# A change to a kernel

A Trainium2 kernel in raw Bass. Each change is traced through the code before it is run; then its result is given, and at the end why.

## The inputs

From the reference program:

~~~python
D_MODEL = 1024
BATCH = 1
SEQ = 512
DEPTH = 2
N_MIXERS = 2
N_MLA_LAYERS = (DEPTH + N_MIXERS - 1) // N_MIXERS
N_RNN_LAYERS = DEPTH // N_MIXERS
N_HEADS = 16
Q_LORA = 384
KV_LORA = 256
QK_NOPE = 64
QK_ROPE = 32
QK_HEAD = QK_NOPE + QK_ROPE
V_HEAD = 64
ROPE_THETA = 10000.0
Q_BLOCK = 128
D_RNN = D_MODEL
RNN_BLOCKS = 4
RNN_BW = D_RNN // RNN_BLOCKS
CONV_W = 4
LRU_C = 8.0
N_EXPERTS = 32
N_GROUPS = 8
EXPERTS_PER_GROUP = N_EXPERTS // N_GROUPS
TOP_K = 2
D_EXPERT = 512
MOE_BLOCK = 128
EPS = 1e-6
kernel_name = "hybrid_mla_rglru_grouped_moe_adaln"
~~~

The reference program's inputs, by name, type and shape:

~~~text
x: float32 [1, 512, 1024]
c: float32 [1, 1024]
positions: int32 [1, 512]
norm_mix: float32 [2, 1024]
norm_ffn: float32 [2, 1024]
w_ada: float32 [2, 1024, 6144]
b_ada: float32 [2, 6144]
mla_w_in: float32 [1, 1024, 672]
mla_q_a_norm: float32 [1, 384]
mla_kv_a_norm: float32 [1, 256]
mla_w_q_b: float32 [1, 384, 1536]
mla_w_kv_b: float32 [1, 256, 2048]
mla_q_norm: float32 [1, 96]
mla_k_norm: float32 [1, 96]
mla_w_o: float32 [1, 1024, 1024]
rnn_w_in: float32 [1, 1024, 2048]
rnn_conv_w: float32 [1, 4, 1024]
rnn_conv_b: float32 [1, 1024]
rnn_lam_f: float32 [1, 1024]
rnn_w_rf: float32 [1, 4, 256, 256]
rnn_b_rf: float32 [1, 1024]
rnn_w_if: float32 [1, 4, 256, 256]
rnn_b_if: float32 [1, 1024]
rnn_lam_b: float32 [1, 1024]
rnn_w_rb: float32 [1, 4, 256, 256]
rnn_b_rb: float32 [1, 1024]
rnn_w_ib: float32 [1, 4, 256, 256]
rnn_b_ib: float32 [1, 1024]
rnn_w_o: float32 [1, 1024, 1024]
w_router: float32 [1024, 32]
router_bias: float32 [32]
moe_w_gu: float32 [2, 32, 1024, 1024]
moe_w_dn: float32 [2, 32, 512, 1024]
~~~

## The kernel

This version passes the check below. Parts that the changes do not touch are left out, as marked.

~~~python
from contextlib import ExitStack
import numpy as np
import concourse.bass as bass
from concourse import mybir
P = 128
F32 = mybir.dt.float32
I32 = mybir.dt.int32
ALU = mybir.AluOpType
ACT = mybir.ActivationFunctionType
AX = mybir.AxisListType
D = 1024
SEQ = 512
KT = D // P
TT = SEQ // P
HALF = 512
# ... lines 16 to 37 left out
ROWS = 32
TILES = P // ROWS
QD = D // TILES
# ... lines 41 to 43 left out
FIXED = 4
CAP = [2, 2, 2, 2, 5, 4, 3, 3, 3] + [2] * (HEAVY - TRIPLE) + [1] * (NE - HEAVY)
FAR_STEP = 8
OVCOL = 85
NCOL = OVCOL + MAX_EXTRA
def column(o, j):
    return o + NE * min(j, 2) + FAR_STEP * max(j - 2, 0)
RUN = ([0, 1, 2, 3, 20, 9, 21, 8, 22, 10, 23, 7, 24, 11, 25, 5, 26, 12, 27, 4, 6]
       + list(range(13, HEAVY)) + [28, 29, 30, 31])
BLOCKS = [(o, j) for o in RUN for j in range(CAP[o])]
NB = len(BLOCKS)
NU = NB // TILES
assert sorted(RUN) == list(range(NE)) and NB == NU * TILES == sum(CAP)
assert max(column(o, j) for o, j in BLOCKS) < OVCOL
# ... lines 58 to 62 left out
PLACE = {_o: _n for _n, _o in enumerate(ORDER)}
RING = 3
IN_SLOT = [len(range(_s, NE, RING)) for _s in range(RING)]
# ... lines 66 to 78 stand in the diff
assert MORE_PLACE % RING == 0 and LAST[ORDER[MORE_PLACE]] <= MORE_BLOCK < BLOCKS.index((ORDER[MORE_PLACE + RING], 0))
VROW = {}
# ... lines 81 to 88 left out
STAGES = {}
OWNER = []
BANK = []
def _stage(name, owners, banks=None):
    STAGES[name] = len(OWNER)
    for n, owner in enumerate(owners):
        BANK.append(len(OWNER) % 8 if banks is None else banks[n])
        OWNER.append(owner)
# ... lines 97 to 106 left out
            _stage(f"tile{l}_{n - 4}", "AD", [2 * (n - 4), 2 * (n - 4) + 1])
# ... lines 108 to 122 left out
_stage("kv", "A" * 16, [0, 1, 2, 3, 4, 5, 6, 7, 2, 3, 4, 5, 6, 7, 6, 7])
_stage("gate0", "DDDD", [2, 3, 4, 5])
# ... lines 125 to 134 stand in the diff
for _b in range(NBLK):
    _stage(f"gate_r{_b}", "AA")
    if _b < NBLK - 1:
        _stage(f"xb{_b + 1}", "DD")
# ... lines 139 to 148 stand in the diff
def evacuated(g):
    who = OWNER[g]
    return who, sum(1 for o in OWNER[:g + 1] if o == who)
def trunk(nc, x, c, positions, norm_mix, norm_ffn, w_ada, b_ada, mla_w_in, mla_q_a_norm, mla_kv_a_norm,
# ... lines 153 to 156 left out
    with ctx:
        def sb(name, shape, dt=F32):
            return ctx.enter_context(nc.sbuf_tensor(name, shape, dt))
        def sem(name):
            return ctx.enter_context(nc.semaphore(name))
        ps = ctx.enter_context(nc.psum_tensor("ps", [P, 8, HALF], F32))
# ... lines 163 to 168 left out
        arena = sb("arena", [P, 18944])
        x_tok = sb("x_tok", [P, TT, D])
        gate_bc = sb("gate_bc", [P, 2, D])
        ident = sb("ident", [P, P])
        ones = sb("ones", [P, P])
        before = sb("before", [P, P])
# ... lines 175 to 186 left out
        scale_col = sb("scale_col", [P, 4, KT])
        shift_col = sb("shift_col", [P, 4, KT])
        ss = sb("ss", [P, TT])
        std = sb("std", [P, TT])
        rstd = sb("rstd", [P, TT])
# ... lines 192 to 197 left out
        up_e = sb("up_e", [P, TT, NE])
# ... lines 199 to 204 stand in the diff
        rs_small = sb("rs_small", [P, 6, TT])
        wtab = sb("wtab", [P, NCOL])
        tok_idx = sb("tok_idx", [P, NCOL], I32)
        order_i = sb("order_i", [P, 1], I32)
        idx_in = sb("idx_in", [P, 1], I32)
# ... lines 210 to 213 left out
        xn_dram = nc.dram_tensor("xn_dram", [SEQ, D], F32)
        cond_dram = nc.dram_tensor("cond_dram", [2 * 6, HALF], F32)
        xn_dram, cond_dram = xn_dram.ap(), cond_dram.ap()
        def view(t, off, *dims):
            n = 1
            for d in dims:
                n *= d
            v = t[:, off:off + n]
            if len(dims) == 2:
                v = v.rearrange("p (a b) -> p a b", a=dims[0])
            elif len(dims) == 3:
                v = v.rearrange("p (a b c) -> p a b c", a=dims[0], b=dims[1])
            assert len(dims) < 4
            return v
# ... lines 228 to 297 left out
        rt = [view(arena, 12800, TT, NE), view(arena, 12928, TT, NE), view(mla_small, 0, TT, NE),
# ... lines 299 to 305 stand in the diff
        ahead = view(arena, 15360, NE, NE)
# ... lines 307 to 313 left out
        slot_i = mla_small[:, 2 * NCOL:3 * NCOL].bitcast(I32)
# ... lines 315 to 317 left out
        acc1_first, acc1_next, acc1_last = view(ring_gu0, 0, 3 * D), view(ring_gu0, 6144, 2 * D), view(arena, 11264, D)
# ... lines 319 to 334 stand in the diff
        S = {}
        for name in (
# ... lines 337 to 340 left out
                "w_o_in", "angle_ready", "trig_ready", "lat_stat", "lat_scaled", "sq_ready", "sq_used", "qk_var",
# ... lines 342 to 349 stand in the diff
                "y_ready", "lam_abs", "lam_exp"):
            S[name] = ctx.enter_context(nc.semaphore(name))
        OV = [{n: ctx.enter_context(nc.semaphore(f"more{l}_{n}")) for n in (
# ... lines 353 to 355 left out
        def bank(g):
            return ps[:, BANK[g], :]
        def chunk(u, k):
            return slice(k, D, KT) if u else slice(k * P, (k + 1) * P)
        def counts(value):
            return not (isinstance(value, int) and value <= 0)
        def emptied(g):
            who, n = evacuated(g)
            return S["a_free" if who == "A" else "d_free"], n
        def last_of(name, count):
# ... lines 366 to 373 stand in the diff
                n[0] += 1
                ins.then_inc(S[name], 1)
                eng.wait_ge(S[name], n[0])
# ... lines 377 to 385 left out
        GU = [view(ring_gu1, 0, KT, D), view(ring_gu0, 0, KT, D), view(arena, 0, KT, D)]
# ... lines 387 to 395 left out
        def landed(place, l):
            return (place // RING + 1 + IN_SLOT[place % RING] * l) * 16
        def gu_landed(place, l):
# ... lines 399 to 408 stand in the diff
            return moe_w_gu[l, e].rearrange("(p k) n -> p (k n)", k=KT)
# ... lines 410 to 412 left out
        def _(sp):
            def load_ada(n):
                ch, hf = divmod(n, 2)
# ... lines 416 to 537 left out
        def _(pool):
# ... lines 539 to 554 left out
            iota(row_id[:, :], [[0, TILES], [1, ROWS]], 0, 0)
# ... lines 556 to 561 stand in the diff
                then(g.memset(inv_freq[:, n:n + 1], float(np.float32(10000.0 ** (-n / RH)))))
# ... lines 563 to 590 left out
            for l in range(2):
# ... lines 592 to 600 left out
                        pool.sem_inc(S["gelu_ready"], 1)
# ... lines 602 to 635 stand in the diff
            pe.wait_ge(S["pool_const"], 1)
# ... lines 637 to 639 left out
            tr(bank(g)[:, 0:NVROW], vrows[:, :], ident[0:NVROW, 0:NVROW]).then_inc(S["unit"], 1)
# ... lines 641 to 697 left out
                    tile_logits(l, TT - 2).then_inc(S["unit"], 1)
                    tile_transposed(l, TT - 1)
                    fold_logits(l, 0, range(TT - 1))
                    tile_logits(l, TT - 1).then_inc(S["unit"], 1)
# ... lines 702 to 883 left out
            for l in range(2):
# ... lines 885 to 944 left out
                mm(later, before[:, :], chosen[:, 1:TT, :], start=True, stop=False)
# ... lines 946 to 974 stand in the diff
# ... lines 975 to 981 left out
# ... lines 982 to 996 stand in the diff
                        for s_ in range(TILES):
                            last = mm(ps[s_ * ROWS:(s_ + 1) * ROWS, pb, 0:2 * QF].rearrange("p (a b) -> p a b", a=2),
                                      rows[:, k, :], pair[:, :, s_, :], start=(k == 0), stop=(k == KT - 1))
                    return last
# ... lines 1001 to 1006 left out
                def block_down(n):
                    o, j = BLOCKS[n]
                    place = PLACE[o]
# ... lines 1010 to 1019 stand in the diff
                        for q in range(TILES):
                            part = slice(q * ROWS, (q + 1) * ROWS)
# ... lines 1022 to 1038 left out
                def more_blocks():
                    o = OV[l]
                    pe.wait_ge(S["more_ready"], l + 1)
                    n_more = pe.value_load(more_i[0:1, 31:32], min_val=0, max_val=MAX_EXTRA)
# ... lines 1043 to 1055 stand in the diff
                                for half in range(2):
                                    for i in (2 * half, 2 * half + 1):
                                        last = to_tokens(4, i % 2, i, [(more_hot, more_yo)])
                                    last.then_inc(o["combined"], 1)
                                    pe.wait_ge(o["added"], u * 2 + half + 1)
                    pe.sem_inc(S["more_pe"], 1)
                pe.sem_inc(OV[l]["dn_done"], 1)
# ... lines 1063 to 1069 stand in the diff
                        pe.wait_ge(S["combine_added"], 4 * NPAIR * l + 2 * (n - TILES))
# ... lines 1071 to 1100 stand in the diff
                        combine(p, half)
# ... lines 1102 to 1113 left out
        def _(act):
# ... lines 1115 to 1274 left out
            for l in range(2):
# ... lines 1276 to 1328 left out
                    for part, g in mine(f"tile{l}_{i}", 2, "A"):
# ... lines 1330 to 1350 left out
                if l == 0:
# ... lines 1352 to 1354 left out
                    act.wait_ge(S["a_free"], evacuated(STAGES["cond1"] + 2)[1])
                    by_tile = cond_dram.rearrange("(n s) c -> s n c", s=TILES)
                    for s_ in range(TILES):
                        act.dma_start(by_tile[s_:s_ + 1], cond_rows[s_ * ROWS:s_ * ROWS + 1, :, :]
# ... lines 1359 to 1381 stand in the diff
                    act.dma_start(shift_col[:, 3, :], chunk_of(3).rearrange("(p k) -> p k", k=KT)).then_inc(S["cond_in"], 16)
                    act.dma_start(scale_col[:, 3, :], chunk_of(4).rearrange("(p k) -> p k", k=KT)).then_inc(S["cond_in"], 16)
                    act.dma_start(gate_bc[:, 0, :], chunk_of(2).partition_broadcast(P)).then_inc(S["cond_in"], 16)
# ... lines 1385 to 1391 left out
                def more_blocks():
                    o = OV[l]
                    act.wait_ge(S["more_ready"], l + 1)
                    act.wait_ge(S["dn_done"], base + MORE_BLOCK + 1)
                    n_more = act.value_load(more_i[0:1, 31:32], min_val=0, max_val=MAX_EXTRA)
                    with act.Fori(0, 2) as group:
                        with act.If(n_more > group * GROUP):
# ... lines 1399 to 1405 stand in the diff
                                A(hsil[:, 0, :], ps[:, 2, 0:QF], ACT.Silu).then_inc(o["sil"], 1)
# ... lines 1407 to 1424 stand in the diff
            v = nc.vector
            def ada_half(n):
                ch, hf = divmod(n, 2)
# ... lines 1428 to 1431 left out
                for k in range(4):
                    w = ada_buf(n)[:, k, :]
                    ck = c_act[:, 4 * hf + k:4 * hf + k + 1]
                    if hf == 0 and k == 0:
                        ins = v.tensor_scalar(acc, w, ck, None, ALU.mult)
# ... lines 1437 to 1470 left out
                v.tensor_copy(dst[:, :], bank(g)[:, 0:width]).then_inc(S["d_free"], 1)
# ... lines 1472 to 1504 left out
                v.tensor_copy(lat[:, i, HALF:LAT], bank(g)[:, 0:LAT - HALF]).then_inc(S["d_free"], 1)
# ... lines 1506 to 1611 left out
                    v.tensor_copy(gate_bc[:, 0, n * HALF:(n + 1) * HALF], bank(g)).then_inc(S["d_free"], 1)
# ... lines 1613 to 1707 left out
                (_, g), = mine(f"tile{l}_{i}", 2, "D")
                dve.wait_ge(S["unit"], g + 1)
                v.tensor_copy(xT[:, i % 2, HALF:2 * HALF], bank(g)).then_inc(S["d_free"], 1)
# ... lines 1711 to 1723 left out
                v.tensor_copy(lgT[:, (TT - 1) * P:SEQ], bank(g)[:, (TT - 1) * P:SEQ]).then_inc(S["d_free"], 1)
# ... lines 1725 to 1745 left out
            for l in range(2):
                if l == 1:
# ... lines 1748 to 1764 left out
                            v.tensor_copy(xb_pad[:, m, 2:2 + SEQ], bank(g)).then_inc(S["d_free"], 1)
# ... lines 1766 to 1781 left out
                    for b in range(NBLK):
# ... lines 1783 to 1798 left out
                        for dr in range(2):
# ... lines 1800 to 1806 left out
                            for m in range(2):
                                n = 2 * dr + m
                                rev = slice(None, None, -1) if dr else slice(None)
                                ins = v.tensor_tensor_scan(rc_s[:, n, rev], r_s[:, n, rev], i_s[:, n, rev], 0.0,
# ... lines 1811 to 1821 left out
# ... lines 1822 to 1835 stand in the diff
                    dve.wait_ge(S["dn_done"], base + n + 1)
                    v.scalar_tensor_tensor(out=yo[:, n % 4, :], in0=ps[:, dn_bank(n), 0:QD], scalar=wtab[:, col:col + 1],
                                           in1=gate_bc[:, 1, l * QD:(l + 1) * QD], op0=ALU.mult, op1=ALU.mult
                                           ).then_inc(S["yo_ready"], 1)
                def hmid_out(n):
                    dve.wait_ge(S["sil_ready"], base + n + 1)
                    v.tensor_tensor(hmid[:, n % 2, :], hsil[:, n % 2, :], ps[:, gu_bank(n), QF:2 * QF], ALU.mult
                                    ).then_inc(S["hmid_ready"], 1)
                    if base + n >= 2:
                        dve.wait_ge(S["dn_done"], base + n - 1)
                    dve.wait_ge(S["hmid_ready"], base + n + 1)
                    v.transpose(hmidT[:, n % 2, :], hmid[:, n % 2, :].rearrange("p (f k) -> p k f", k=FT)
                                ).then_inc(S["hmidT_ready"], 1)
# ... lines 1849 to 1886 left out
# ... lines 1887 to 1899 stand in the diff
                                            op0=ALU.mult, op1=ALU.add))
                v.tensor_copy(cnt, bank(g)[:, 0:NE]).then_inc(S["d_free"], 1)
# ... lines 1902 to 1905 left out
                v.scalar_tensor_tensor(out=flat(row_at), in0=flat(blk), scalar=-float(ROWS),
# ... lines 1907 to 1931 stand in the diff
# ... lines 1932 to 1935 left out
# ... lines 1936 to 1941 stand in the diff
# ... lines 1942 to 1944 left out
# ... lines 1945 to 1950 stand in the diff
                row8, col8, sc8, wt8, den = (pick8[:, n, :] for n in range(5))
                then(v.tensor_tensor(sel, both, by_choice(row_at), ALU.mult))
# ... lines 1953 to 1959 stand in the diff
                then(v.reciprocal(den[:, 0:TT], den[:, 0:TT]))
                for k in range(2):
                    ins = v.tensor_tensor(wt8[:, k * TT:(k + 1) * TT], sc8[:, k * TT:(k + 1) * TT], den[:, 0:TT], ALU.mult)
                then(ins)
                def hots(ns):
                    for n in ns:
                        v.tensor_scalar(hot_row[:, n, :], row_id[:, :], row8[:, n:n + 1], None, ALU.is_equal)
                        v.tensor_scalar(hot_col[:, n, 0:NCOL], col_id[:, 0:NCOL], col8[:, n:n + 1], val[:, n:n + 1],
                                        ALU.is_equal, ALU.mult)
# ... lines 1969 to 1978 stand in the diff
                v.tensor_copy(wtab[:, :], bank(gs_)[:, NCOL:2 * NCOL])
                then(v.tensor_scalar(empty, bank(gs_)[:, 0:NCOL], 0.0, float(SKIP), ALU.is_equal, ALU.mult))
                v.scalar_tensor_tensor(out=slot, in0=bank(gs_)[:, 0:NCOL], scalar=-1.0, in1=empty, op0=ALU.add,
# ... lines 1982 to 1990 stand in the diff
# ... lines 1991 to 1997 left out
                    v.tensor_copy(more_i[:, 31:32], cum[0:1, NE - 1:NE]).then_inc(S["more_ready"], 1)
# ... lines 1999 to 2004 left out
                def more_blocks():
                    o = OV[l]
                    dve.wait_ge(S["more_ready"], l + 1)
                    n_more = dve.value_load(more_i[0:1, 31:32], min_val=0, max_val=MAX_EXTRA)
# ... lines 2009 to 2014 stand in the diff
                                dve.wait_ge(o["hmid"], ub + 1)
                                v.transpose(hmidT[:, 0, :], hmid[:, 0, :].rearrange("p (f k) -> p k f", k=FT)
                                            ).then_inc(o["hmidT"], 1)
                                dve.wait_ge(o["dn_done"], ub + 2)
# ... lines 2019 to 2034 left out
                        tile_added(4, i % 2, i).then_inc(S["combine_added"], 1)
                def tokens_hot(n):
                    c_ = column(*BLOCKS[n])
                    v.tensor_scalar(tok_hot[n % 4], col_id[:, :], tok_f[:, c_:c_ + 1], None, ALU.is_equal
                                    ).then_inc(S["tok_hot_ready"], 1)
                for n in range(NB):
                    if n == MORE_BLOCK + 1:
                        down_out(n - 1)
# ... lines 2043 to 2055 stand in the diff
                        added(NPAIR - 2, 1)
# ... lines 2057 to 2060 left out
                    if n not in (0, TILES, MORE_BLOCK + 1, NB - 1):
# ... lines 2062 to 2071 stand in the diff
                    dve.wait_ge(S["unit"], STAGES[f"last{l}"] + 2 * (i + 1))
                    tile_added(4 * ((i + 1) % 2), 0, i).then_inc(S["combine_added"], 1)
                    dve.wait_ge(S["combine_added"], 4 * NPAIR * l + 4 * (NPAIR - 1) + i + 1)
# ... lines 2075 to 2078 left out
                dve.sem_inc(S["d_free"], 8)
# ... lines 2080 to 2102 left out
~~~

## The check

Each version is built for the chip and then run in the instruction-level simulator with its race detector on. The run must end, and the outputs must be finite and agree with the reference within bounds. A version can fail by a data race, a semaphore race, a deadlock, NaN or inf, wrong values, a read of memory that it has not written, or a refusal by the build. The simulator fills memory that was never written with NaN and refuses most reads of bytes that still belong to an earlier tile.

## Change 1, to the kernel above

~~~diff
--- before.py
+++ after.py
@@ -66,13 +66,13 @@
 LAST = {_o: max(n for n, b in enumerate(BLOCKS) if b[0] == _o) for _o in ORDER}
 NPAIR = NB // 2
 EARLY = TILES
+NPICK = 2 * FIXED
 COMBINED = {n: [((n - TILES) // 2, n % 2)] for n in range(TILES, NB - 4)}
 COMBINED[NB - 4] = [(NPAIR - 4, 0)]
 COMBINED[NB - 3] = [(NPAIR - 4, 1), (NPAIR - 3, 0)]
 COMBINED[NB - 2] = [(NPAIR - 3, 1)]
 MORE_PLACE = 12
 MORE_UNIT = 5
-MORE_SET = MORE_UNIT % 2
 MORE_BLOCK = TILES * MORE_UNIT + TILES - 1
 assert [PLACE[BLOCKS[n][0]] for n in (NB - 2, NB - 1)] == [NE - 2, NE - 1] and (NE - 2) % RING == 0
 assert sum(COMBINED.values(), []) == [(p, h) for p in range(NPAIR - 2) for h in range(2)]
@@ -125,10 +125,7 @@
 _project_and_route(0)
 _stage("cond1", "AAA", [3, 4, 5])
 _stage("rank0", "DD", [6, 7])
-_stage("picks0_0", "AD", [2, 3])
-_stage("picks0_1", "A", [4])
 _stage("slots0", "D", [4])
-_stage("picks0_2", "A", [7])
 _stage("last0", "D" * 8, range(8))
 _stage("norm2", "AD" * 4)
 _stage("xb0", "DD")
@@ -139,10 +136,7 @@
     _stage(f"rg{_b}", "A" * 8)
 _project_and_route(1)
 _stage("rank1", "DD", [6, 7])
-_stage("picks1_0", "AD", [2, 3])
-_stage("picks1_1", "A", [4])
 _stage("slots1", "D", [4])
-_stage("picks1_2", "A", [7])
 _stage("last1", "D" * 8, range(8))
 def before_in_bank(g):
     return max((n for n in range(g) if BANK[n] == BANK[g]), default=-1)
@@ -199,6 +193,7 @@
         down_g = sb("down_g", [P, TT, NG])
         keyadd = sb("keyadd", [P, NE])
         pidx = sb("pidx", [P, 1])
+        pquart = sb("pquart", [P, 1])
         row_id = sb("row_id", [P, P])
         col_id = sb("col_id", [P, SEQ])
         val = sb("val", [P, 2 * TT])
@@ -299,7 +294,6 @@
               view(mla_small, 128, TT, NE), view(arena, 13056, TT, NE), view(arena, 13184, TT, NE),
               view(mla_small, 256, TT, NE), view(mla_small, 384, TT, NE), view(mla_big, 0, TT, NE)]
         picked_hot = [view(arena, 12288, TT, P), view(gate_bc[:, 0, :], HALF, TT, P)]
-        picked_rows = [arena[:, 13312:13312 + D], gate_bc[:, 0, :]]
         chosen = view(arena, 16640, TT, NE)
         chosen_sums = view(arena, 16640, TT, TT * NE)
         keys = view(arena, 16800, TT, FIXED)
@@ -319,16 +313,18 @@
         acc1 = [acc1_first[:, n * D:(n + 1) * D] for n in range(3)] + [acc1_next[:, n * D:(n + 1) * D] for n in range(2)]
         acc1 = acc1 + [acc1_last]
         xn_moe = view(arena, 12288, TT, D)
-        xg = view(arena, 12288, D)
-        xgT = view(arena, 14336, 2, KT, P)
+        xg = view(arena, 12288, 4, QD)
+        xgT = view(arena, 14336, 4, KT, ROWS)
         yo = view(arena, 16384, 4, QD)
         hsil = view(arena, 17408, 2, QF)
         hmid = view(arena, 17664, 2, QF)
         hmidT = view(arena, 17920, 2, P)
         tok_f = view(mla_big, TT * NE, NCOL)
-        tok_hot = [view(arena, 13312, SEQ), view(arena, 13824, SEQ), gate_bc[:, 1, HALF:D], view(arena, 18176, SEQ)]
-        more_yo = view(arena, 18688, QD)
-        more_hot = gate_bc[:, 0, 0:HALF]
+        tok_hot = [view(arena, 13312, SEQ), view(arena, 13824, SEQ), gate_bc[:, 1, HALF:D], view(arena, 15360, SEQ)]
+        more_hot = view(arena, 15872, SEQ)
+        more_yo = view(arena, 18176, QD)
+        more_xg = view(arena, 18432, QD)
+        more_xgT = view(arena, 18688, KT, ROWS)
         lam_c = sb("lam_c", [P, 2, KT])
         lam_m2 = view(lam_t.rearrange("p a b -> p (a b)"), 0, 2, KT)
         first_s = sb("first_s", [P, 4])
@@ -342,8 +338,8 @@
                 "qk_std", "rope_done", "qkn_ready", "qkT_made", "qT_ready", "kT_ready", "s_ready", "nmax_ready",
                 "p_ready", "spread_done", "spread_out", "pT_made", "pT_a", "pT_d", "pv_done", "rrec_ready", "o_done", "router_in",
                 "scores_ready", "route_ready", "pre_ready", "picks_ready", "std_ready", "mix_std", "mix_rstd", "mix_a", "mix_d", "cond_saved", "cond_in", "chosen_ready", "order_ready", "hot_ready", "xn_saved0", "xn_saved1", "xn_saved2", "xn_saved3",
-                "slots_ready", "more_ready", "gathered", "tok_hot_ready", "combined", "combine_added",
-                "gu_in0", "gu_in1", "gu_in2", "dn_in0", "dn_in1", "dn_in2", "gu_done", "dn_done", "xT_made",
+                "slots_ready", "more_ready", "gathered0", "gathered1", "gathered2", "gathered3", "tok_hot_ready", "combined", "combine_added",
+                "gu_in0", "gu_in1", "gu_in2", "dn_in0", "dn_in1", "dn_in2", "gu_done", "dn_done", "picked", "rows_turned",
                 "xT_a", "xT_d", "sil_ready", "hmid_ready", "hmidT_ready", "yo_ready", "stage_in0", "stage_in1",
                 "stage_in2", "stage_used", "acc1_zero", "acc1_bias", "out_done",
                 "wx_in", "wg_in", "wr_in", "xc_ready", "gz_ready", "gs_ready", "gelu_ready", "t_ready", "p_ready1", "rc_ready", "st_ready",
@@ -366,8 +362,6 @@
             return {OWNER[g]: g for g in range(STAGES[name], STAGES[name] + count)}.values()
         def mine(name, count, who):
             return [(n, STAGES[name] + n) for n in range(count) if OWNER[STAGES[name] + n] == who]
-        def picked_bank(l, t, hf):
-            return STAGES[f"picks{l}_{t + hf}"] if t else STAGES[f"picks{l}_0"] + hf
         def in_order(eng, name):
             n = [0]
             def then(ins):
@@ -399,10 +393,11 @@
             return landed(place, l) + (16 * (FT + l) if place % RING == RING - 1 else 0)
         def dn_landed(place, l):
             return landed(place, l) + (16 * (FT - 1) if place % RING == 0 else 0)
+        xn_quarters = xn_dram.rearrange("t (s d) -> (t s) d", s=TILES)
         def gu_bank(n):
-            return 5 if n < EARLY and n % 2 else 2
+            return (5 if n < EARLY else 0) if n % 2 else 2
         def dn_bank(n):
-            return 6 if n < EARLY and n % 2 else 3
+            return (6 if n < EARLY else 1) if n % 2 else 3
         def gone(place, l):
             return NB * l + LAST[ORDER[place]] + 1
         def gu_rows(l, e):
@@ -556,6 +551,8 @@
             iota(col_id[:, :], [[1, SEQ]], 0, 0)
             iota(pidx[:, :], [[0, 1]], 0, 1)
             iota(keyadd[:, :], [[-1, NE]], NE - 1, 0)
+            for q in range(TILES):
+                then(g.memset(pquart[q * ROWS:(q + 1) * ROWS, :], float(q)))
             for e in range(FIXED):
                 then(g.memset(keyadd[:, e:e + 1], float(32768 << (FIXED - 1 - e))))
             for n in range(RH):
@@ -602,34 +599,34 @@
                 for i in range(TT):
                     pool.wait_ge(S[f"xn_saved{i}"], 16 * (l + 1))
                 pool.wait_ge(S["slots_ready"], l + 1)
-                def gather(t):
-                    pool.wait_ge(S["xT_made"], NU * l + (1 if t == 2 else t))
-                    for q in range(TILES):
-                        col = column(*BLOCKS[TILES * t + q])
-                        part = slice(q * ROWS, (q + 1) * ROWS)
-                        g.indirect_dma_start(xg[part, :], None, xn_dram,
-                                             bass.IndirectOffsetOnAxis(ap=tok_idx[0:ROWS, col:col + 1], axis=0),
-                                             bounds_check=SEQ - 1, oob_is_err=False).then_inc(S["gathered"], 16)
-                for t in range(2, MORE_UNIT + 2):
-                    gather(t)
+                def gather(n):
+                    col = column(*BLOCKS[n])
+                    if n < NPICK + 4:
+                        pool.wait_ge(S["picked"], NPICK * (l + 1))
+                    else:
+                        pool.wait_ge(S["rows_turned"], NB * l + n - 3)
+                    g.indirect_dma_start(xg[:, n % 4, :], None, xn_quarters,
+                                         bass.IndirectOffsetOnAxis(ap=tok_idx[:, col:col + 1], axis=0),
+                                         bounds_check=TILES * SEQ - 1, oob_is_err=False).then_inc(S[f"gathered{n % 4}"], 16)
+                for n in range(NPICK, MORE_BLOCK + 1):
+                    gather(n)
                 o = OV[l]
                 pool.wait_ge(S["more_ready"], l + 1)
-                pool.wait_ge(S["xT_made"], NU * l + MORE_UNIT + 2)
                 n_more = pool.value_load(more_i[0:1, 31:32], min_val=0, max_val=MAX_EXTRA)
                 with pool.Fori(0, 2) as group:
                     with pool.If(n_more > group * GROUP):
                         with pool.Fori(group * GROUP, group * (MAX_EXTRA - GROUP) + GROUP) as u:
-                            g.tensor_copy(idx_in[0:ROWS, :], tok_idx[0:ROWS, bass.ds(u + OVCOL, 1)]).then_inc(o["idx"], 1)
+                            g.tensor_copy(idx_in[:, :], tok_idx[:, bass.ds(u + OVCOL, 1)]).then_inc(o["idx"], 1)
                             pool.wait_ge(o["idx"], u + 1)
                             pool.sem_inc(S["pool_step"], 1)
-                            g.indirect_dma_start(xg[0:ROWS, :], None, xn_dram,
-                                                 bass.IndirectOffsetOnAxis(ap=idx_in[0:ROWS, :], axis=0),
-                                                 bounds_check=SEQ - 1, oob_is_err=False).then_inc(o["gathered"], 16)
+                            g.indirect_dma_start(more_xg, None, xn_quarters,
+                                                 bass.IndirectOffsetOnAxis(ap=idx_in[:, :], axis=0),
+                                                 bounds_check=TILES * SEQ - 1, oob_is_err=False).then_inc(o["gathered"], 16)
                             pool.wait_ge(o["gathered"], u * 16 + 16)
                             pool.wait_ge(o["xT_made"], u + 1)
                             pool.sem_inc(S["pool_step"], 1)
-                for t in range(MORE_UNIT + 2, NU):
-                    gather(t)
+                for n in range(MORE_BLOCK + 1, NB):
+                    gather(n)
         @block.tensor
         def _(pe):
             mm, tr = nc.tensor.matmul, nc.tensor.transpose
@@ -946,29 +943,22 @@
                 pe.wait_ge(S["pre_ready"], l + 1)
                 mm(bank(g)[:, 0:NE], ones[:, :], chosen_sums[:, 3, 0:NE], start=True, stop=True).then_inc(S["unit"], 1)
                 mm(later, ones[:, :], chosen_sums[:, 0:TT - 1, 0:NE], start=False, stop=True).then_inc(S["unit"], 1)
-                def pick_rows(t, hf):
-                    g = picked_bank(l, t, hf)
-                    pe.wait_ge(*emptied(before_in_bank(g)))
+                base = NB * l
+                def pick(b):
+                    e, half = divmod(b, 2)
+                    if b >= 2:
+                        pe.wait_ge(S["rows_turned"], base + b - 1)
                     for i in range(TT):
-                        pe.wait_ge(S["picks_ready"], 2 * TT * l + TT * t + i + 1)
-                        last = mm(bank(g), picked_hot[t][:, i, :], x_tok[:, i, hf * HALF:(hf + 1) * HALF],
-                                  start=(i == 0), stop=(i == TT - 1))
-                    last.then_inc(S["unit"], 1)
-                def picks_transposed(t):
-                    for hf in range(2):
-                        pe.wait_ge(*emptied(picked_bank(l, t, hf)))
-                    if t:
-                        pe.wait_ge(S["xT_a"], NU * l + t)
-                        pe.wait_ge(S["xT_d"], NU * l + t)
-                    for k in range(KT):
-                        last = tr(ps[:, k // 4, (k % 4) * P:(k % 4 + 1) * P], picked_rows[t][:, chunk(1, k)], ident[:, :])
-                    last.then_inc(S["xT_made"], 1)
-                for hf in range(2):
-                    pick_rows(0, hf)
+                        pe.wait_ge(S["picks_ready"], TT * (FIXED * l + e) + i + 1)
+                        hot = picked_hot[e // 2][:, i, (e % 2 * 2 + half) * ROWS:(e % 2 * 2 + half + 1) * ROWS]
+                        for s_ in range(TILES):
+                            last = mm(ps[s_ * ROWS:(s_ + 1) * ROWS, b % 2, 0:QD], hot, x_tok[:, i, s_ * QD:(s_ + 1) * QD],
+                                      start=(i == 0), stop=(i == TT - 1))
+                    last.then_inc(S["picked"], 1)
                 for n in range(2):
                     pe.wait_ge(*emptied(STAGES[f"logits{l}_{n}"]))
-                picks_transposed(0)
-                pick_rows(1, 0)
+                pick(0)
+                pick(1)
                 def slots_products():
                     g = STAGES[f"slots{l}"]
                     pe.wait_ge(*emptied(before_in_bank(g)))
@@ -982,15 +972,6 @@
                 if l == 0:
                     for last_unit in last_of("cond1", 3):
                         pe.wait_ge(*emptied(last_unit))
-                base = NB * l
-                def rows_transposed(t):
-                    pe.wait_ge(S["gathered"], ((NU - 2) * l + t - 1) * 16 * TILES)
-                    pe.wait_ge(S["xT_a"], NU * l + t)
-                    pe.wait_ge(S["xT_d"], NU * l + t)
-                    for k in range(KT):
-                        last = tr(ps[:, k // 4, (k % 4) * P:(k % 4 + 1) * P], xg[:, chunk(1, k)],
-                                  ident[:, :])
-                    last.then_inc(S["xT_made"], 1)
                 def gate_up(pb, rows, w, ks):
                     for k in ks:
                         pair = w[:, k, :].rearrange("p (two s f) -> p two s f", two=2, s=TILES)
@@ -1010,10 +991,10 @@
                     pe.wait_ge(S["hmidT_ready"], base + n + 1)
                     if j == 0:
                         pe.wait_ge(S[f"dn_in{place % RING}"], dn_landed(place, l))
-                    if n >= EARLY:
-                        pe.wait_ge(S["yo_ready"], base + n)
-                    elif base + n >= 2:
+                    if base + n >= 2:
                         pe.wait_ge(S["yo_ready"], base + n - 1)
+                    if n == TILES + 1:
+                        pe.wait_ge(S["rows_turned"], base + NPICK)
                     down(dn_bank(n), hmidT[:, n % 2, :], DN[place % RING]).then_inc(S["dn_done"], 1)
                 def to_tokens(bank0, cols, i, blocks):
                     for b, (hot, rows) in enumerate(blocks):
@@ -1043,13 +1024,9 @@
                     with pe.Fori(0, 2) as group:
                         with pe.If(n_more > group * GROUP):
                             with pe.Fori(group * GROUP, group * (MAX_EXTRA - GROUP) + GROUP) as u:
-                                pe.wait_ge(o["gathered"], u * 16 + 16)
-                                for k in range(KT):
-                                    last = tr(ps[:, k // 4, (k % 4) * P:(k % 4 + 1) * P], xg[:, chunk(1, k)], ident[:, :])
-                                last.then_inc(o["xT_made"], 1)
                                 pe.wait_ge(o["xT_ready"], u + 1)
                                 pe.wait_ge(o["w_in"], u * 32 + 32)
-                                gate_up(2, xgT[:, MORE_SET, :, 0:ROWS], GU[0], range(KT)).then_inc(o["gu_done"], 1)
+                                gate_up(2, more_xgT, GU[0], range(KT)).then_inc(o["gu_done"], 1)
                                 pe.wait_ge(o["hmidT"], u + 1)
                                 down(3, hmidT[:, 0, :], DN[0]).then_inc(o["dn_done"], 1)
                                 pe.wait_ge(o["yo"], u + 1)
@@ -1063,7 +1040,6 @@
                 for n in range(NB):
                     if n == TILES:
                         block_down(n - 1)
-                        picks_transposed(1)
                     if n == MORE_BLOCK + 1:
                         block_down(n - 1)
                         pe.wait_ge(S["yo_ready"], base + n)
@@ -1071,30 +1047,27 @@
                         more_blocks()
                     o, j = BLOCKS[n]
                     place = PLACE[o]
-                    t, q = divmod(n, TILES)
-                    if q == 0:
-                        pe.wait_ge(S["xT_a"], NU * l + t + 1)
-                        pe.wait_ge(S["xT_d"], NU * l + t + 1)
+                    if n in (1, 2, 3):
+                        pick(n + 1)
+                    pe.wait_ge(S["xT_a"], base + n + 1)
+                    if n < 2:
+                        pe.wait_ge(S["xT_d"], 2 * l + n + 1)
                     if n == NB - 1:
                         combine(NPAIR - 2, 0)
                         block_down(n - 1)
                         combine(NPAIR - 2, 1)
                     if j == 0:
                         pe.wait_ge(S[f"gu_in{place % RING}"], gu_landed(place, l))
-                    if n >= EARLY:
-                        pe.wait_ge(S["hmid_ready"], base + n)
-                    elif base + n >= 2:
+                    if base + n >= 2:
                         pe.wait_ge(S["hmid_ready"], base + n - 1)
-                    mine_rows = xgT[:, t % 2, :, q * ROWS:(q + 1) * ROWS]
-                    gate_up(gu_bank(n), mine_rows, GU[place % RING], range(KT // 2))
-                    if q == TILES - 2 and t and t + 1 < NU:
-                        rows_transposed(t + 1)
-                    gate_up(gu_bank(n), mine_rows, GU[place % RING], range(KT // 2, KT)).then_inc(S["gu_done"], 1)
+                    if n == TILES + 1:
+                        pe.wait_ge(S["rows_turned"], base + NPICK - 1)
+                    gate_up(gu_bank(n), xgT[:, n % 4, :, :], GU[place % RING], range(KT)).then_inc(S["gu_done"], 1)
                     if n == TILES - 1:
+                        for b in range(TILES + 1, NPICK):
+                            pick(b)
                         slots_products()
-                        pick_rows(1, 1)
                     if n == TILES:
-                        pe.wait_ge(*emptied(picked_bank(l, 1, 1)))
                         pe.wait_ge(*emptied(STAGES[f"slots{l}"]))
                         pe.wait_ge(S["yo_ready"], base + TILES)
                     for p, half in COMBINED.get(n, []):
@@ -1359,23 +1332,14 @@
                                       ).then_inc(S["cond_saved"], 16)
                 base = NB * l
                 u = 2 * l + 1
-                def rows_out(t):
-                    act.wait_ge(S["xT_made"], NU * l + t + 1)
-                    if t >= 2:
-                        act.wait_ge(S["gu_done"], base + TILES * (t - 1))
-                    for k in range(4):
-                        last = A(xgT[:, t % 2, k, :], ps[:, 0, k * P:(k + 1) * P], ACT.Identity,
+                def rows_scaled(n):
+                    act.wait_ge(S["rows_turned"], base + n + 1)
+                    for k in range(KT // 2 if n < 2 else KT):
+                        last = A(xgT[:, n % 4, k, :], xgT[:, n % 4, k, :], ACT.Identity,
                                  scale=scale_col[:, u, k:k + 1], bias=shift_col[:, u, k:k + 1])
                     last.then_inc(S["xT_a"], 1)
-                def picks_out(t, hf):
-                    g = picked_bank(l, t, hf)
-                    act.wait_ge(S["unit"], g + 1)
-                    A(picked_rows[t][:, hf * HALF:(hf + 1) * HALF], bank(g), ACT.Copy).then_inc(S["a_free"], 1)
-                act.wait_ge(S["xn_saved1"], 16 * (l + 1))
-                picks_out(0, 0)
-                act.wait_ge(S["xn_saved2"], 16 * (l + 1))
-                rows_out(0)
-                picks_out(1, 0)
+                rows_scaled(0)
+                rows_scaled(1)
                 def conditioning_in():
                     act.wait_ge(S["cond_saved"], 16 * TILES)
                     chunk_of = lambda ch: cond_dram[2 * ch:2 * ch + 2, :].rearrange("h c -> (h c)")
@@ -1399,7 +1363,7 @@
                             with act.Fori(group * GROUP, group * (MAX_EXTRA - GROUP) + GROUP) as ub:
                                 act.wait_ge(o["xT_made"], ub + 1)
                                 for k in range(KT):
-                                    last = A(xgT[:, MORE_SET, k, :], ps[:, k // 4, (k % 4) * P:(k % 4 + 1) * P], ACT.Identity,
+                                    last = A(more_xgT[:, k, :], more_xgT[:, k, :], ACT.Identity,
                                              scale=scale_col[:, u, k:k + 1], bias=shift_col[:, u, k:k + 1])
                                 last.then_inc(o["xT_ready"], 1)
                                 act.wait_ge(o["gu_done"], ub + 1)
@@ -1407,18 +1371,14 @@
                 for n in range(NB):
                     if n == MORE_BLOCK + 1:
                         more_blocks()
-                    if n == TILES:
-                        picks_out(1, 1)
-                        rows_out(1)
                     if l == 0 and n == MORE_BLOCK + TILES:
-                        act.wait_ge(S["more_pe"], 1)
                         conditioning_in()
-                    if n % TILES == TILES - 1 and n >= TILES and n // TILES + 1 < NU:
-                        rows_out(n // TILES + 1)
                     act.wait_ge(S["gu_done"], base + n + 1)
                     if base + n >= 2:
                         act.wait_ge(S["hmid_ready"], base + n - 1)
                     A(hsil[:, n % 2, :], ps[:, gu_bank(n), 0:QF], ACT.Silu).then_inc(S["sil_ready"], 1)
+                    if n + 2 < NB:
+                        rows_scaled(n + 2)
         @block.vector
         def _(dve):
             then = in_order(dve, "dve_order")
@@ -1822,14 +1782,22 @@
                 logits_out(l)
                 base = NB * l
                 u = 2 * l + 1
-                def rows_out(t):
-                    dve.wait_ge(S["xT_made"], NU * l + t + 1)
-                    if t >= 2:
-                        dve.wait_ge(S["gu_done"], base + TILES * (t - 1))
-                    for k in range(4, KT):
-                        last = v.tensor_scalar(xgT[:, t % 2, k, :], ps[:, 1, (k - 4) * P:(k - 3) * P],
-                                               scale_col[:, u, k:k + 1], shift_col[:, u, k:k + 1],
-                                               ALU.mult, ALU.add)
+                def rows_turned(n):
+                    if n >= 4:
+                        dve.wait_ge(S["gu_done"], base + n - 3)
+                    if n < NPICK:
+                        dve.wait_ge(S["picked"], NPICK * l + n + 1)
+                        src = ps[:, n % 2, 0:QD]
+                    else:
+                        dve.wait_ge(S[f"gathered{n % 4}"], 16 * ((NB - NPICK) // 4 * l + (n - NPICK) // 4 + 1))
+                        src = xg[:, n % 4, :]
+                    v.transpose(xgT[:, n % 4, :, :].rearrange("p k r -> p (k r)"), src.rearrange("p (c k) -> p k c", k=KT)
+                                ).then_inc(S["rows_turned"], 1)
+                def rows_half_scaled(n):
+                    dve.wait_ge(S["rows_turned"], base + n + 1)
+                    for k in range(KT // 2, KT):
+                        last = v.tensor_scalar(xgT[:, n % 4, k, :], xgT[:, n % 4, k, :], scale_col[:, u, k:k + 1],
+                                               shift_col[:, u, k:k + 1], ALU.mult, ALU.add)
                     last.then_inc(S["xT_d"], 1)
                 def down_out(n):
                     col = column(*BLOCKS[n])
@@ -1887,13 +1855,11 @@
                 ranks = bank(g + 1)[:, 0:TT * NE].rearrange("p (i e) -> p i e", i=TT)
                 then(v.scalar_tensor_tensor(out=keys, in0=ranks[:, :, 0:FIXED], scalar=1.0, in1=chosen[:, :, 0:FIXED],
                                             op0=ALU.add, op1=ALU.mult))
-                def picks_hot(t):
+                def picks_hot(e):
                     for i in range(TT):
-                        for e in range(2):
-                            ins = v.tensor_scalar(picked_hot[t][:, i, e * 2 * ROWS:(e + 1) * 2 * ROWS],
-                                                  col_id[:, 1:2 * ROWS + 1], keys[:, i, 2 * t + e:2 * t + e + 1],
-                                                  rstd[:, i:i + 1], ALU.is_equal, ALU.mult)
-                        ins.then_inc(S["picks_ready"], 1)
+                        v.tensor_scalar(picked_hot[e // 2][:, i, e % 2 * 2 * ROWS:(e % 2 + 1) * 2 * ROWS],
+                                        col_id[:, 1:2 * ROWS + 1], keys[:, i, e:e + 1], rstd[:, i:i + 1],
+                                        ALU.is_equal, ALU.mult).then_inc(S["picks_ready"], 1)
                 picks_hot(0)
                 key, cnt, order, ncap, nblk, nov, cum, ovb, one_row = (ex[:, n, :] for n in range(9))
                 then(v.scalar_tensor_tensor(out=key, in0=bank(g)[:, 0:NE], scalar=float(NE), in1=keyadd[:, :],
@@ -1907,25 +1873,29 @@
                                        in1=bank(g + 1)[:, 0:TT * NE], op0=ALU.mult, op1=ALU.add
                                        ).then_inc(S["d_free"], 1)
                 dve.wait_ge(S["d_free"], evacuated(g + 1)[1])
+                dve.wait_ge(S["xn_saved2"], 16 * (l + 1))
+                rows_turned(0)
+                rows_half_scaled(0)
                 picks_hot(1)
+                rows_turned(1)
+                rows_half_scaled(1)
                 dve.wait_ge(S["xn_saved3"], 16 * (l + 1))
                 then(v.tensor_tensor(ahead, key.rearrange("p (o e) -> p o e", o=1).to_broadcast([P, NE, NE]),
                                      key.rearrange("p (e o) -> p e o", o=1).to_broadcast([P, NE, NE]), ALU.is_gt))
                 then(v.tensor_reduce(order, ahead, AX.X, ALU.add))
-                dve.wait_ge(S["xn_saved1"], 16 * (l + 1))
-                g = STAGES[f"picks{l}_0"] + 1
-                dve.wait_ge(S["unit"], g + 1)
-                v.tensor_copy(picked_rows[0][:, HALF:2 * HALF], bank(g)).then_inc(S["d_free"], 1)
                 then(v.scalar_tensor_tensor(out=ord_f[0:NE, 0:NE], in0=order[0:NE, :], scalar=pidx[0:NE, :],
                                             in1=up_e[0:NE, 0, :], op0=ALU.is_equal, op1=ALU.mult))
                 then(v.tensor_reduce(ord_f[0:NE, NE:NE + 1], ord_f[0:NE, 0:NE], AX.X, ALU.add))
                 v.tensor_copy(order_i[0:NE, :], ord_f[0:NE, NE:NE + 1]).then_inc(S["order_ready"], 1)
+                hmid_out(0)
+                rows_turned(2)
+                picks_hot(2)
                 then(v.tensor_scalar(ncap, order, float(HEAVY), None, ALU.is_lt))
                 for rank, when in ((TRIPLE, ALU.is_lt), (FIXED, ALU.is_ge), (FIXED, ALU.is_equal), (FIXED, ALU.is_equal),
                                    (FIXED + 1, ALU.is_equal)):
                     then(v.scalar_tensor_tensor(out=ncap, in0=order, scalar=float(rank), in1=ncap, op0=when, op1=ALU.add))
-                dve.wait_ge(S["xn_saved2"], 16 * (l + 1))
-                rows_out(0)
+                hmid_out(1)
+                rows_turned(3)
                 then(v.tensor_scalar(nblk, cnt, 1.0 / ROWS, (ROWS - 1.0) / (2 * ROWS), ALU.mult, ALU.add))
                 then(v.tensor_scalar(nblk, nblk, ROUNDER, None, ALU.add))
                 then(v.scalar_tensor_tensor(out=nov, in0=nblk, scalar=-ROUNDER, in1=ncap, op0=ALU.add,
@@ -1936,6 +1906,7 @@
                 then(v.scalar_tensor_tensor(out=ovb, in0=cum, scalar=float(OVCOL), in1=nov, op0=ALU.add,
                                             op1=ALU.subtract))
                 then(v.tensor_tensor(ovb, ovb, ncap, ALU.subtract))
+                picks_hot(3)
                 per_token = lambda t: t.rearrange("p (o e) -> p o e", o=1).to_broadcast([P, TT, NE])
                 then(v.scalar_tensor_tensor(out=col_at, in0=blk, scalar=float(NE), in1=per_token(order),
                                             op0=ALU.mult, op1=ALU.add))
@@ -1945,6 +1916,8 @@
                 then(v.tensor_tensor(col_ov, blk, per_token(ovb), ALU.add))
                 then(v.tensor_tensor(over, blk, per_token(ncap), ALU.is_ge))
                 then(v.copy_predicated(flat(col_at), flat(over).bitcast(I32), flat(col_ov)))
+                hmid_out(2)
+                rows_turned(4)
                 both = arena[:, 12800:12800 + 2 * TT * NE].rearrange("p (k x) -> p k x", k=2)
                 by_choice = lambda t: flat(t).rearrange("p (o x) -> p o x", o=1).to_broadcast([P, 2, TT * NE])
                 sel8 = sel.rearrange("p k (i e) -> p (k i) e", e=NE)
@@ -1953,7 +1926,8 @@
                 then(v.tensor_reduce(row8, sel8, AX.X, ALU.add))
                 then(v.tensor_tensor(sel, both, by_choice(col_at), ALU.mult))
                 then(v.tensor_reduce(col8, sel8, AX.X, ALU.add))
-                hmid_out(0)
+                hmid_out(3)
+                rows_turned(5)
                 then(v.tensor_tensor(sel, both, by_choice(scores), ALU.mult))
                 then(v.tensor_reduce(sc8, sel8, AX.X, ALU.add))
                 then(v.tensor_tensor(den[:, 0:TT], sc8[:, 0:TT], sc8[:, TT:2 * TT], ALU.add))
@@ -1969,10 +1943,9 @@
                         v.tensor_scalar(hot_col[:, n, NCOL:2 * NCOL], col_id[:, 0:NCOL], col8[:, n:n + 1], wt8[:, n:n + 1],
                                         ALU.is_equal, ALU.mult).then_inc(S["hot_ready"], 1)
                 hots(range(TT))
-                hmid_out(1)
+                rows_turned(6)
                 hots(range(TT, 2 * TT))
-                hmid_out(2)
-                hmid_out(3)
+                rows_turned(7)
                 gs_ = STAGES[f"slots{l}"]
                 empty, slot = slot_f[:, 0, :], slot_f[:, 1, :]
                 dve.wait_ge(S["unit"], gs_ + 1)
@@ -1982,9 +1955,9 @@
                                        op1=ALU.add).then_inc(S["d_free"], 1)
                 dve.wait_ge(S["d_free"], evacuated(gs_)[1])
                 then(v.tensor_copy(slot_i, slot))
-                v.tensor_scalar(tok_idx[:, :], slot_i, 1, None, ALU.logical_shift_right).then_inc(S["slots_ready"], 1)
-                dve.wait_ge(S["slots_ready"], l + 1)
-                then(v.tensor_copy(tok_f, tok_idx[:, :]))
+                then(v.tensor_scalar(slot_i, slot_i, 1, None, ALU.logical_shift_right))
+                then(v.tensor_copy(tok_f, slot_i))
+                v.tensor_scalar(tok_idx[:, :], tok_f, float(TILES), pquart[:, :], ALU.mult, ALU.add).then_inc(S["slots_ready"], 1)
                 def more_set():
                     for half in range(2):
                         part = slice(half * HALF_EXTRA, (half + 1) * HALF_EXTRA)
@@ -2009,6 +1982,9 @@
                     with dve.Fori(0, 2) as group:
                         with dve.If(n_more > group * GROUP):
                             with dve.Fori(group * GROUP, group * (MAX_EXTRA - GROUP) + GROUP) as ub:
+                                dve.wait_ge(o["gathered"], ub * 16 + 16)
+                                v.transpose(more_xgT.rearrange("p k r -> p (k r)"), more_xg.rearrange("p (c k) -> p k c", k=KT)
+                                            ).then_inc(o["xT_made"], 1)
                                 dve.wait_ge(o["sil"], ub + 1)
                                 v.tensor_tensor(hmid[:, 0, :], hsil[:, 0, :], ps[:, 2, QF:2 * QF], ALU.mult
                                                 ).then_inc(o["hmid"], 1)
@@ -2043,13 +2019,10 @@
                         more_blocks()
                     if n == TILES:
                         down_out(n - 1)
-                        rows_out(1)
                         for early in range(TILES - 1):
                             tokens_hot(early)
                     if l == 0 and n == 2 * MORE_BLOCK:
                         conditioning_set()
-                    if n % TILES == TILES - 1 and n >= TILES and n // TILES + 1 < NU:
-                        rows_out(n // TILES + 1)
                     if n == NB - 1:
                         added(NPAIR - 2, 0)
                         down_out(n - 1)
@@ -2062,10 +2035,11 @@
                         down_out(n - 1)
                     if n == TILES + 1:
                         more_set()
-                        dve.wait_ge(S["more_ready"], l + 1)
                         tokens_hot(n - 2)
                     if n > TILES:
                         tokens_hot(n - 1)
+                    if NPICK <= n + 3 < NB and n > TILES:
+                        rows_turned(n + 3)
                 tokens_hot(NB - 1)
                 down_out(NB - 1)
                 for i in range(TT):
~~~

### Trace

1. Hunks in order.
- Constants: `NPICK = 2 * FIXED` (8) added, `MORE_SET` removed.
- Stages: all `picks*` removed, so unit, `a_free` and `d_free` counts shift.
- `pquart` is added, `picked_rows` removed.
- Arena views: `xg` 12288..13312, `xgT` 14336..15360, `tok_hot[3]` 15360, `more_hot` 15872, `more_yo` 18176, `more_xg` 18432, `more_xgT` 18688..18944.
- Semaphores: `picked`, `rows_turned`, `gathered0..3`.
- Banks: late odd blocks use 0 (gate/up) and 1 (down).
- Pool: `pquart` memsets, one gather per block.
- PE: `pick(b)` in banks 0/1, transposes gone, waits loosened.
- ACT: `rows_scaled`, with the `more_pe`, `xn_saved1` and `xn_saved2` waits gone.
- DVE: `rows_turned`, `rows_half_scaled`, moved `hmid_out`, quarter indices, and both the `xn_saved1` and `more_ready` waits gone.

2. Sizes. `RUN` uses 20 to 27 apart from `range(13,HEAVY)`, so HEAVY is 20. CAP sums to 26+22+12 = 60, so NB = 60 and NU = 15. Blocks 0..7 are orders 0..3, two each. Gathers cover 8..59, 52 in all, 13 per slot. This equals `(NB - NPICK) // 4`.

3. Stage counts. Four `pick_rows` units, three A evacuations and one D evacuation go together with their four stages. `slots` directly follows `rank`, and the eight D stages of `last` still match `dve.sem_inc(S["d_free"], 8)`. Consistent.

4. Data layout. Partition q*32+r holds quarter q of token row r; `row_id` repeats 0..31 four times, so `slot_i` is replicated. The index is 4*token+q, and `pquart` holds q on partitions starting at 0, 32, 64, 96. The transpose of `"p (c k) -> p k c"` puts feature q*256+c*8+k on partition q*32+c at k, which is p*8+k. That matches `"(p k) n -> p (k n)"`. The bound 2047 equals 4*511+3. The Trainium skill's SBUF and PSUM pages let VectorE read PSUM; the transpose source is one bank, fp32.

5. Pick banks. `pick(b)` writes four quadrants of bank b%2, each with its own start at i=0. The PSUM page of the Trainium skill clears bits per bank and quadrant, so the four groups do not disturb each other. Is bank reuse guarded? pick(2) waits `rows_turned >= base+1`, meaning block 0 was read. Block 5's gate/up takes bank 0 after `rows_turned >= base+7`; its down takes bank 1 after base+8. Closed.

6. Early blocks by hand, l=0.
- DVE turns 0, makes `picks_hot(1)`, turns 1, then raises `order_ready`; `hmid_out(0)` needs gate/up 0, which needs only `xT_a` 1 and `xT_d` 1 plus weights.
- PE at n=1 picks 2 once block 0 is turned; DVE then turns 2 and makes `picks_hot(2)`. PE at n=3 picks 4 with these hots.
- `hmid_out(3)` needs `dn_done` 2, and gate/up 3 precedes picks 5..7. pick(7) needs `rows_turned` 6, coming after `hmid_out(3)`. No cycle there.

7. Middle trip. DVE trip n runs `rows_turned(n + 3)`, needing `gu_done` n, already met. gather(12) waits `rows_turned` 9, the read of block 8 in the same slot. ACT after Silu n scales n+2, turned at DVE trip n-1. Last trip: n=56 turns 59. Closed for ordinary blocks.

8. Trip around MORE_BLOCK = 23. Pool issues gathers 8..23, then enters the extra-block loop, and only afterwards gathers 24. DVE trip 21 executes `rows_turned(24)`, which waits for `gathered0`. If `n_more > 0`, Pool sits at `pool.wait_ge(o["xT_made"], u + 1)`, raised only by DVE's `more_blocks()` at trip 24. DVE cannot reach trip 24. That is a deadlock whenever an extra block exists. With `n_more == 0` Pool skips the loop and gathers 24. The printed lines do not show whether the drawn inputs overflow; the capacities look fitted to avoid it.

9. Loosened down wait. `block_down(6)` now waits yo count base+5, while combine at n=8 needs yo of block 5. Is it ordered? DVE issues `tokens_hot(5)` after `down_out(5)`, so a wait on `tok_hot_ready` inside combine would order it. That body is left out; no fault is claimed.

10. `conditioning_in` without `more_pe`: it writes `gate_bc[:, 0, :]`. `more_hot` has left that buffer, and `picked_hot[1]` was last read by pick(7), before the `gu_done` counts ACT has met by n=27. Closed.

11. Removed `xn_saved` waits. `xn_moe` is 12288..16384, 1024 per token tile, saved by DMA under `xn_saved0..3`. `xgT` (14336) lies over tile 2 and is first written after DVE's `xn_saved2` wait. ACT's in-place scaling inherits it through `rows_turned`. `ahead`, later `tok_hot[3]`, lies over tile 3 and follows `xn_saved3`. `xg` is written after Pool waits for all four.

12. Tile 1 is 13312..14336, exactly `tok_hot[0]` and `tok_hot[1]`. DVE writes them in `tokens_hot(0)` and `tokens_hot(1)` at n = 4. Formerly DVE waited `xn_saved1` before the `picked_rows[0]` copy; that wait is deleted with the copy. Could a gather carry the order? Pool waits for `xn_saved1`, but DVE first waits on a gather at trip 5, in `rows_turned(8)`, after the writes. The slots chain goes from DVE to Pool. Whether `xn_saved2` or `xn_saved3` reaching full count helps depends on the SDMA engines that each save uses: the DMA page of the Trainium skill says completion is not FIFO per issuing engine. PE's picks read `x_tok`, not `xn_moe`. No printed path through `xn_saved1` orders the tile 1 save's read before the DVE write; DVE lines 1849 to 1886 are left out.

13. Weighing. The `xn_saved1` order, if it is missing, is met on any input, at layer 0 block 4, as a DMA read of arena 13312..14336 against the DVE write of `tok_hot[0]`. Elapsed time makes wrong bytes unlikely, but the race detector looks for ordering. The deadlock of step 8 needs an overflow. An unseen wait could close step 12 and let the run pass. The forecast is a data race.

Verdict before the run: it fails with a data race (chance of passing: 39 in 100).

### Result

The version passed the check. It also gave the right result on a Trainium2 chip.

## Why change 1 passed

A near version failed with a semaphore race:

~~~text
SemaphoreRace: DVE (I-16630) waits for semaphore $180 gathered >= 16, which can be met by Pool (I-1848) (incremented it to 16) and also by Pool (I-1860) (incremented it to 64): on hardware the wait may pass after either.
~~~

From that version to this one:

~~~diff
--- before.py
+++ after.py
@@ -339,5 +339,5 @@
                 "p_ready", "spread_done", "spread_out", "pT_made", "pT_a", "pT_d", "pv_done", "rrec_ready", "o_done", "router_in",
                 "scores_ready", "route_ready", "pre_ready", "picks_ready", "std_ready", "mix_std", "mix_rstd", "mix_a", "mix_d", "cond_saved", "cond_in", "chosen_ready", "order_ready", "hot_ready", "xn_saved0", "xn_saved1", "xn_saved2", "xn_saved3",
-                "slots_ready", "more_ready", "gathered", "tok_hot_ready", "combined", "combine_added",
+                "slots_ready", "more_ready", "gathered0", "gathered1", "gathered2", "gathered3", "tok_hot_ready", "combined", "combine_added",
                 "gu_in0", "gu_in1", "gu_in2", "dn_in0", "dn_in1", "dn_in2", "gu_done", "dn_done", "picked", "rows_turned",
                 "xT_a", "xT_d", "sil_ready", "hmid_ready", "hmidT_ready", "yo_ready", "stage_in0", "stage_in1",
@@ -608,5 +608,5 @@
                     g.indirect_dma_start(xg[:, n % 4, :], None, xn_quarters,
                                          bass.IndirectOffsetOnAxis(ap=tok_idx[:, col:col + 1], axis=0),
-                                         bounds_check=TILES * SEQ - 1, oob_is_err=False).then_inc(S["gathered"], 16)
+                                         bounds_check=TILES * SEQ - 1, oob_is_err=False).then_inc(S[f"gathered{n % 4}"], 16)
                 for n in range(NPICK, MORE_BLOCK + 1):
                     gather(n)
@@ -1790,5 +1790,5 @@
                         src = ps[:, n % 2, 0:QD]
                     else:
-                        dve.wait_ge(S["gathered"], 16 * ((NB - NPICK) * l + n - NPICK + 1))
+                        dve.wait_ge(S[f"gathered{n % 4}"], 16 * ((NB - NPICK) // 4 * l + (n - NPICK) // 4 + 1))
                         src = xg[:, n % 4, :]
                     v.transpose(xgT[:, n % 4, :, :].rearrange("p k r -> p (k r)"), src.rearrange("p (c k) -> p k c", k=KT)
~~~

The riskiest new access is DVE's read of `xg[:, n % 4, :]`, because four gathers can be in flight at once. For `n < NPICK + 4`, blocks 8 to 11, `gather` waits only on `picked`.

The near version gave all of them one `gathered`. Its message says the DVE wait for 16 can be met by the Pool increment to 16 and also by the one to 64. The latter fits the fourth gather, whose count ends at 64. The rule is in the message, and the Trainium skill's DMA page agrees for the chip: two DMAs in flight sharing one semaphore can fill each other's count, so where each slot is waited for separately, as here, and not by the total of all DMAs in flight, each slot in flight needs its own.

Here `.then_inc(S[f"gathered{n % 4}"], 16)` separates the slots. Within a slot, `pool.wait_ge(S["rows_turned"], NB * l + n - 3)` holds gather(12) until rows_turned is 9, so block 8 has been turned. That turn had itself waited for `gathered0 >= 16`. Each semaphore thus has one gather pending.

Counts agree: 52 gathered blocks make 13 per slot and layer, a target of 16 for block 8, 32 for block 12, and 16 * 14 for block 8 of layer 1. The first layer 1 gathers follow `picked >= NPICK * (l + 1)`, reached after layer 0's turns.

The trace in hindsight. Step 12 decided the forecast. It found the `xn_saved1` wait deleted and turned "no printed path" into a race on `tok_hot[0]`. That wait stood before the copy into `picked_rows[0]`, also at 13312, and the copy went with it. The removal alone proved no unordered write: DVE's waits for `xn_saved2` and `xn_saved3` still stand before it.

Step 7 checked slot reuse, gather(12) after turn 9, but never asked which gathers could meet `gathered{n % 4}`. Blocks 8 to 11 sharing only the `picked` wait would have shown why the names are split.

Step 8 holds: `rows_turned(24)` at DVE trip 21 needs five gathers on `gathered0`, while Pool places gather(24) after its extra-block loop. Both waits are printed, so the passing version has this deadlock when `n_more > 0`. The checked inputs likely give `n_more` 0; an overflow is not run.

To carry over. When one gather becomes several in flight over rotating slots, check that each slot has its own completion semaphore and that its next gather waits until the previous one has been consumed. A deleted wait is a question about the remaining order, not yet a race.
